# A change to a kernel

A Trainium2 kernel in raw Bass. Each change is traced through the code before it is run; then its result is given, and at the end why.

## The inputs

From the reference program:

~~~python
D_MODEL = 1024
BATCH = 1
SEQ = 1024
DEPTH = 2
F32 = jnp.float32
EPS = 1e-6
Q_BLOCK = 128
ROPE_THETA = 500000.0
ROT_FRACTION = 4
SSD_HEADS = 4
SSD_HEAD_DIM = 64
SSD_D_INNER = SSD_HEADS * SSD_HEAD_DIM
SSD_GROUPS = 2
SSD_STATE = 128
SSD_CONV = 4
SSD_CONV_DIM = SSD_D_INNER + 2 * SSD_GROUPS * SSD_STATE
SSD_CHUNK = 128
DSA_HEADS = 4
DSA_HEAD_DIM = 64
IDX_HEADS = 8
IDX_DIM = 64
IDX_TOPK_MAX = 256
MLA_HEADS = 4
MLA_Q_RANK = 256
MLA_KV_RANK = 128
MLA_NOPE = 64
MLA_ROPE = 32
MLA_V = 64
FOX_HEADS = 4
FOX_HEAD_DIM = 64
FOX_FORGET_BIAS_INIT = 2.0
MIX_WIDTH = SSD_D_INNER + DSA_HEADS * DSA_HEAD_DIM + MLA_HEADS * MLA_V + FOX_HEADS * FOX_HEAD_DIM
IN_COLS = sum(IN_SPLITS)
MOE_GROUPS = 4
MOE_EXPERTS_PER_GROUP = 8
MOE_EXPERTS = MOE_GROUPS * MOE_EXPERTS_PER_GROUP
MOE_TOPK = 2
MOE_FF = 256
MOE_BLOCK = 128
kernel_name = 'hybrid_ssd_dsa_mla_fox_hmoe'
~~~

The reference program's inputs, by name, type and shape:

~~~text
x: float32 [1, 1024, 1024]
positions: int32 [1, 1024]
norm_mix: float32 [2, 1024]
w_in: float32 [2, 1024, 3184]
ssd_conv_w: float32 [2, 4, 768]
ssd_conv_b: float32 [2, 768]
ssd_dt_bias: float32 [2, 4]
ssd_a_log: float32 [2, 4]
ssd_d: float32 [2, 4]
ssd_norm: float32 [2, 256]
mla_q_norm: float32 [2, 256]
mla_w_uq: float32 [2, 256, 384]
mla_kv_norm: float32 [2, 128]
mla_w_ukv: float32 [2, 128, 512]
fox_f_bias: float32 [2, 4]
w_out: float32 [2, 1024, 1024]
norm_ffn: float32 [2, 1024]
router_group_w: float32 [2, 1024, 4]
router_group_b: float32 [2, 4]
router_expert_w: float32 [2, 1024, 32]
router_expert_b: float32 [2, 32]
expert_w_gate: float32 [2, 32, 1024, 256]
expert_w_up: float32 [2, 32, 1024, 256]
expert_w_down: float32 [2, 32, 256, 1024]
final_norm: float32 [1024]
~~~

## The kernel

This version passes the check below. Parts that the changes do not touch are left out, as marked.

~~~python
from contextlib import ExitStack
import numpy as np
import concourse.bass as bass
from concourse import mybir
F32 = mybir.dt.float32
I32 = mybir.dt.int32
BF16 = mybir.dt.bfloat16
ALU = mybir.AluOpType
ACT = mybir.ActivationFunctionType
AX_X = mybir.AxisListType.X
P = 128
EPS = 1e-6
NEG = -1e30
DEPTH, SEQ, D = 2, 1024, 1024
T = SEQ // P
K = D // P
HALF = 512
NH, HD = 4, 64
CONV, CONV_DIM = 4, 768
CB = CONV_DIM // P
IDX_HEADS = 8
TOPK = 256
Q_RANK, KV_RANK, NOPE, ROPE_D = 256, 128, 64, 32
DQ = NOPE + ROPE_D
GROUPS, PER_GROUP, FF = 4, 8, 256
EXPERTS = GROUPS * PER_GROUP
N_ASSIGN = 2 * SEQ
# ... lines 28 to 33 left out
COLS = dict(z=(0, 256), xbc=(256, 1024), dt=(1024, 1028), dsa=(1028, 1412), idxq=(1412, 1924),
# ... lines 35 to 43 left out
        self.eng, self.sem, self.n = eng, sem, 0
# ... lines 45 to 50 left out
def trunk(nc, x_in, positions, norm_mix, w_in, conv_w, conv_b, dt_bias, a_log, ssd_d, ssd_norm,
# ... lines 52 to 55 left out
    with ctx:
# ... lines 57 to 59 left out
        HT = sb("normed_cols", [P, K, SEQ])
        YT = sb("heads_cols", [P, K, SEQ])
        WR = sb("w_ring", [P, 2, K, HALF])
        G = sb("group_arena", [P, 17024])
# ... lines 64 to 67 left out
        before = sb("before", [P, P])
# ... lines 69 to 88 left out
        def g(off, *shape, dt=F32, parts=P):
            n = int(np.prod(shape))
            v = G[0:parts, off:off + n]
            if dt is not F32:
                v = v.bitcast(dt)
            if len(shape) == 2:
                v = v.rearrange("p (a b) -> p a b", a=shape[0])
            if len(shape) == 3:
                v = v.rearrange("p (a b c) -> p a b c", a=shape[0], b=shape[1])
            return v
        PS = [ctx.enter_context(nc.psum_tensor(f"bank{i}", [P, 2 * HALF], F32)) for i in range(4)]
        def bank(i):
            return PS[i // 2][:, (i % 2) * HALF:(i % 2 + 1) * HALF]
        layer_sems = []
        def sem(name):
            s = ctx.enter_context(nc.semaphore(name))
            layer_sems.append(s)
            return s
# ... lines 107 to 117 left out
        setup_vec = ctx.enter_context(nc.semaphore("setup_vec"))
        setup_ang = ctx.enter_context(nc.semaphore("setup_ang"))
        phase_done = sem("phase_done")
        params_in = sem("params_in")
        gain_in = sem("gain_in")
        w_loaded = [sem("w_loaded0"), sem("w_loaded1")]
        w_used = sem("w_used")
        squares = sem("squares")
        mean_ready = sem("mean_ready")
        root_ready = sem("root_ready")
        rows_normed = sem("rows_normed")
        tr_ready = sem("tr_ready")
        tr_taken = [sem("tr_taken_vec"), sem("tr_taken_act")]
        proj_ready = sem("proj_ready")
        proj_taken = sem("proj_taken")
        vec_chain = sem("vec_chain")
        act_chain = sem("act_chain")
        pool_chain = sem("pool_chain")
        conv_done = sem("conv_done")
        silu_done = sem("silu_done")
        v2a = sem("vec_to_act")
        a2v = sem("act_to_vec")
        v2p = sem("vec_to_pe")
        p2v = sem("pe_to_vec")
        stage_out = [sem(f"stage_out{i}") for i in range(4)]
        picked = sem("picked")
        early_start = sem("early_start")
        early_masks = sem("early_masks")
        early_counts = sem("early_counts")
# ... lines 147 to 152 stand in the diff
        ssd_weights = sem("ssd_weights")
        ssd_out = sem("ssd_out")
        ssd_state = sem("ssd_state")
        ssd_y = sem("ssd_y")
        lg_ready = sem("lg_ready")
        lg_taken = sem("lg_taken")
        rel_ready = sem("rel_ready")
        rel_taken = sem("rel_taken")
        masked = sem("masked")
        max_ready = sem("max_ready")
        p_ready = sem("p_ready")
        o_ready = sem("o_ready")
        o_taken = sem("o_taken")
        roped = sem("roped")
        fox_rows = sem("fox_rows")
        fox_rows_in = sem("fox_rows_in")
        out_ready = sem("out_ready")
        out_taken = sem("out_taken")
        mla_w = sem("mla_w")
        router_w = sem("router_w")
        h2_out = sem("h2_out")
        idx_ready = sem("idx_ready")
        over_idx = sem("over_idx")
        tile_mean = sem("tile_mean")
        tile_root = sem("tile_root")
        xg_in = [sem("xg_in0"), sem("xg_in1")]
        gu_in = [sem(f"gu_in{i}") for i in range(NW)]
        dn_in = [sem(f"dn_in{i}") for i in range(NW)]
# ... lines 181 to 215 left out
        CHUNKS = [
# ... lines 217 to 219 left out
            ([COLS["dsa"], COLS["idxk"]], [("row", "dsa", 0, 456)]),
# ... lines 221 to 226 left out
        OUT_CHUNK = len(CHUNKS)
        CONV_ORDER = (4, 5, 0, 1, 2, 3)
        PHASE = {name: i for i, name in enumerate(("ssd_proj", "dsa_proj", "dsa", "mla_proj",
                                                   "fox", "experts"))}
        N_STAGED = 3 * T
        def uses(chunks):
            for c in chunks:
                for use in CHUNKS[c][1]:
                    for part in range(T if use[0] == "row" else 2):
                        yield c, use, part, use == CHUNKS[c][1][-1] and part == (T if use[0] == "row" else 2) - 1
        ssd_qk, ssd_dd = (bank(2), bank(7)), (bank(3), bank(6))
        z = g(0, T, 256)
        raw = g(2048, CB, SEQ + 3)
        xc = YT[:, 2:8, :]
        dtT = g(8216, SEQ, parts=NH)
        acsT = g(9240, SEQ, parts=NH)
        tmpT = g(10264, SEQ, parts=NH)
        tmpT2 = g(11288, SEQ, parts=NH)
        diag_last = g(12312, T, NH, parts=NH)
        dtac = g(12344, 2, T, NH)
        nacr = g(12408, T, NH)
        eac = g(12440, T, NH)
        lastb = g(12472, T, NH)
        dte = g(12504, T, NH)
        dec = g(12536, T, NH)
        state = g(12568, 2, 256)
        ssd_tmp = g(13080, 2, 256)
        tmp_sq = g(5120, 256)
        xb = g(2048, 2, 512)
        seg = g(3072, 2, 512)
        xdt = g(4096, 2, 256)
        xdd = g(4608, 2, 256)
        rowI = g(0, T, 512)
        rowC = g(4096, T, 456)
        scores = g(0, 4224)
# ... lines 262 to 267 stand in the diff
        flipped = {T - 2: YT[:, 6, 0:(T - 1) * P], T - 1: YT[:, 7, :]}
        at = 11328
        for t in LATE:
            flipped[t] = g(at, (t + 1) * P)
            at += (t + 1) * P
        early_mask = g(6464, HALF, dt=BF16)
        junk = [g(15680 + (t % 2) * HALF, HALF, dt=BF16) for t in range(T - 2)] + [g(6976, HALF, dt=BF16), early_mask]
        pick_a, pick_b = g(6464, SEQ), g(16000, SEQ)
        kdup = YT[:, 4:6, :].rearrange("p a (t n) -> p a t n", t=T)
        wI = g(4224, T, 8)
        thr = g(4352, 6, 8)
        hit_i = g(4400, T - 2, dt=I32)
        sel_small = g(4416, 512)
        ones_row = g(4928, SEQ)
        ATT_DSA = (YT[:, 4:6, :], YT[:, 6:8, :], g(5952, 2, 256))
        S_OFF = {}
        off = 0
        for t in range(2, T):
# ... lines 286 to 294 stand in the diff
        vM = g(8192, T, NH, HD)
        q_rows = g(10240, 2, NH * DQ)
        k_rows = [g(11008, NH * DQ), g(16512, NH * DQ)]
        rtmp = g(16000, 4, 128)
        latent_sq = g(7488, 256)
        cqT = YT[:, 6:8, :]
        ckvT = gain
        qA = HT[:, 0:4, :]
        kA = HT[:, 4:8, :]
        fox_v = [g(10240, T // 2, NH, HD), g(16000, T // 2, NH, HD)]
        fT, fT2, fcum, nfcum = (HT[96:96 + NH, i, :] for i in range(4))
        ATT_FOX = ATT_MLA
        pos_i = g(0, T, dt=I32)
        posf = g(8, T)
# ... lines 309 to 316 stand in the diff
            "fox": dict(q=lambda h, t: qA[0:66, h, t * P:(t + 1) * P], k=lambda h, a, b: kA[0:66, h, a:b],
                        v=lambda h, b: fox_v[b // 4][:, b % 4, h, :], scale=1.0, at=ATT_FOX, out=6),
        }
        RL = g(0, T, 36)
        rw = g(288, K, 36)
        msk = g(576, T, EXPERTS)
        O1 = g(832, T, EXPERTS)
        O2 = g(1088, T, EXPERTS)
        M12 = g(1344, T, EXPERTS)
        rank = g(1600, T, EXPERTS)
        base = g(1856, EXPERTS)
        obase = g(1888, EXPERTS)
        cnt = g(1920, EXPERTS)
        sm = g(1952, 16, T)
        cande = g(2080, T, EXPERTS)
        cande2 = g(2336, T, EXPERTS)
        wts = g(16600, 2, T)
        dest_i = g(16616, 2, T, dt=I32)
        idx_i = g(16640, SLOT_ROWS, dt=I32)
        normed = g(4096, T, D)
        row_hot = g(12288, 2 * T, P)
        blk_hot = g(14336, 2 * T, SLOT_ROWS)
        slot_at = g(15104, 2, 2 * T)
        slot_at_i = g(15136, 2, 2 * T, dt=I32)
        Wgu = [buf.rearrange("p a b -> p (a b)").rearrange("p (g k n) -> p g k n", g=2, k=K)
               for buf in (WR[:, 0, :, :], WR[:, 1, :, :], HT[:, 0:4, :], HT[:, 4:8, :])]
        Wd = [YT[:, 2 * i:2 * i + 2, :] for i in range(NW)]
        over_f = g(16700, OVER + 1)
# ... lines 345 to 352 left out
        back = (WR[:, :, :, :].rearrange("p s (a b) n -> p (s a) (b n)", b=2), YT)
        @block.sync
        def _(sp):
# ... lines 356 to 364 left out
            sp.dma_start(ys_dram[EXPERTS * P:, :].rearrange("(a p) d -> p a d", p=P),
                         YT[:, 0:1, :].to_broadcast([P, SLOT_ROWS - EXPERTS, D])).then_inc(setup_dma2, 16)
            layer_end(sp, -1)
            with sp.Fori(0, DEPTH) as l:
                def load_chunk(c):
                    if c >= 2:
                        sp.wait_ge(w_used, c - 1)
                    at = 0
                    spans = CHUNKS[c][0] if c < OUT_CHUNK else [((c - OUT_CHUNK) * HALF, (c - OUT_CHUNK + 1) * HALF)]
                    src = w_in if c < OUT_CHUNK else w_out
                    for a, b in spans:
                        sp.dma_start(WR[:, c % 2, :, at:at + b - a],
                                     src[l, :, a:b].rearrange("(k p) n -> p k n", p=P)).then_inc(w_loaded[c % 2], 16)
                        at += b - a
                load_chunk(0)
                sp.dma_start(prow[0:24, :], conv_w[l].rearrange("i (c p) -> (i c) p", p=P)).then_inc(params_in, 16)
                sp.dma_start(prow[24:30, :], conv_b[l].rearrange("(c p) -> c p", p=P)).then_inc(params_in, 16)
                sp.dma_start(prow[30:32, :], ssd_norm[l].rearrange("(c p) -> c p", p=P)).then_inc(params_in, 16)
                sp.dma_start(prow[32:34, :], q_norm[l].rearrange("(c p) -> c p", p=P)).then_inc(params_in, 16)
                sp.dma_start(prow[34:35, :], kv_norm[l].rearrange("(c p) -> c p", p=P)).then_inc(params_in, 16)
                for dst, v in ((hvec[:, 0:1], dt_bias), (hvec[:, 1:2], a_log), (forget_bias[96:96 + NH, :], f_bias)):
                    sp.dma_start(dst, v[l].rearrange("(h a) -> h a", a=1)).then_inc(params_in, 16)
                sp.dma_start(dskip[:, :], ssd_d[l, :].unsqueeze(0).to_broadcast([P, NH])).then_inc(params_in, 16)
                sp.dma_start(rbias[:, 0:GROUPS], rg_b[l, :].unsqueeze(0).to_broadcast([P, GROUPS])).then_inc(params_in, 16)
                sp.dma_start(rbias[:, GROUPS:], re_b[l, :].unsqueeze(0).to_broadcast([P, EXPERTS])).then_inc(params_in, 16)
                for c in range(1, 7):
                    load_chunk(c)
                first = sum(1 for _ in uses(SSD_CHUNKS + DSA_CHUNKS))
                later = list(uses(LATER_CHUNKS))
                for i, (c, use, part, last_use) in enumerate(later):
                    width, name, hs = use[3] if use[0] == "row" else HALF, use[1], slice(part * HALF, (part + 1) * HALF)
                    if name != "foxf":
                        sp.wait_ge(proj_taken, first + i + 1)
                        if name == "mla":
                            dst = mla_dram[part * P:(part + 1) * P, :]
                        elif name == "foxv":
                            dst = fox_v_dram[part * P:(part + 1) * P, :]
# ... lines 402 to 408 stand in the diff
                sp.wait_ge(proj_taken, first + len(later))
# ... lines 410 to 415 stand in the diff
                sp.wait_ge(fox_rows, 1)
                for h in range(NH):
# ... lines 418 to 423 stand in the diff
                reached(sp, PHASE["fox"])
                sp.dma_start(gain[:, :], norm_ffn[l, :].unsqueeze(0).to_broadcast([P, D])).then_inc(gain_in, 16)
                sp.dma_start(rw[:, :, 0:GROUPS], rg_w[l].rearrange("(k p) n -> p k n", p=P)).then_inc(router_w, 16)
                sp.dma_start(rw[:, :, GROUPS:], re_w[l].rearrange("(k p) n -> p k n", p=P)).then_inc(router_w, 16)
                sp.wait_ge(setup_dma2, 16)
                sp.wait_ge(gains_in, 32)
                for t in range(T):
                    sp.wait_ge(rows_normed, t + 1)
                    sp.dma_start(h2_dram[t * P:(t + 1) * P, :], normed[:, t, :]).then_inc(h2_out, 16)
                sp.dma_start(gain[:, :], gains_dram[l + 1, :].unsqueeze(0).to_broadcast([P, D])).then_inc(gain_in, 16)
                sp.wait_ge(out_ready, 2 * T)
                def load_gu(e, s):
                    sp.dma_start(Wgu[s][:, 0, :, :], w_gate[l, e].rearrange("(p k) n -> p k n", k=K)).then_inc(gu_in[s], 16)
                    sp.dma_start(Wgu[s][:, 1, :, :], w_up[l, e].rearrange("(p k) n -> p k n", k=K)).then_inc(gu_in[s], 16)
                def load_dn(e, s):
                    sp.dma_start(Wd[s], w_down[l, e].rearrange("(p k) n -> p k n", k=2)).then_inc(dn_in[s], 16)
                for w in range(2):
                    load_gu(w, w)
                    load_dn(w, w)
                sp.wait_ge(p2v, 2)
                for w in range(2, NW):
                    load_gu(w, w)
                    load_dn(w, w)
                def store_y(e, s):
                    sp.wait_ge(y_lo, e + 1)
                    settled(sp, y_hi, e + 1)
                    sp.dma_start(ys_dram[bass.ds(e * P, P), :], yb[:, s, :]).then_inc(y_out[s], 16)
                with sp.Fori(0, QUADS - 1) as quad:
# ... lines 452 to 480 left out
        def _(pool):
# ... lines 482 to 485 left out
            chain(pool.memset(causal[:, :], 0.0))
            chain(pool.affine_select(out=causal_t[:, :], in_=causal[:, :], compare_op=ALU.is_ge, fill=NEG,
                                     base=0, pattern=[[1, P]], channel_multiplier=-1))
            chain(pool.affine_select(out=causal[:, :], in_=causal[:, :], compare_op=ALU.is_ge, fill=NEG,
                                     base=0, pattern=[[-1, P]], channel_multiplier=1))
            chain(pool.memset(ones[:, :], 1.0))
            chain(pool.affine_select(out=before[:, :], in_=ones[:, :], compare_op=ALU.is_gt, fill=0.0,
                                     base=0, pattern=[[1, P]], channel_multiplier=-1))
            chain(pool.memset(pick_head[:, :, :], 0.0))
            chain(pool.affine_select(out=pick_head[:, :, :], in_=pick_head[:, :, :], compare_op=ALU.not_equal,
                                     fill=1.0, base=0, pattern=[[-1, NH], [0, P]], channel_multiplier=1))
            chain(pool.iota(more_than[:, :], pattern=[[P, N_ASSIGN // P - 1]], base=P, channel_multiplier=0,
                            allow_small_or_imprecise_dtypes=True))
            chain(pool.iota(iota[:, :], pattern=[[1, P]], base=0, channel_multiplier=0,
                            allow_small_or_imprecise_dtypes=True))
            chain(pool.iota(tok[:, :], pattern=[[P, T]], base=0, channel_multiplier=1,
                            allow_small_or_imprecise_dtypes=True))
            chain(pool.iota(bits[:, :], pattern=[[1, 31]], base=0, channel_multiplier=0))
            pool.sem_inc(setup_done, 1)
            layer_end(pool, -1)
            with pool.Fori(0, DEPTH) as l:
                chain = Chain(pool, pool_chain)
                cols = slice(EARLY[0] - 2, EARLY[-1] - 1)
                count, want, cur, cand, hit = (thr[:, i, cols] for i in (0, 2, 3, 4, 5))
                pool.wait_ge(early_start, 1)
                for b in range(30, -1, -1):
                    chain(pool.tensor_tensor(cand.bitcast(I32), cur.bitcast(I32), bits[:, b:b + 1].to_broadcast([P, len(EARLY)]), ALU.add))
                    pool.tensor_scalar(early_mask, flipped[T - 1], cand, None, ALU.is_ge).then_inc(early_masks, 1)
                    pool.wait_ge(early_counts, 31 - b)
# ... lines 515 to 520 stand in the diff
                pool.wait_ge(idx_ready, 1)
                for e in range(EXPERTS):
                    s = e % 2
                    if e >= 2:
                        pool.wait_ge(x_turned, e - 1)
                    pool.indirect_dma_start(
                        out=xg[:, s, :], out_offset=None, in_=h2_dram,
                        in_offset=bass.IndirectOffsetOnAxis(ap=idx_i[:, e:e + 1], axis=0)).then_inc(xg_in[s], 16)
                n_over = pool.value_load(over_i[0:1, 0:1], min_val=0, max_val=OVER)
                with pool.Fori(0, OVER) as j:
                    with pool.If(n_over > j):
                        e = j + EXPERTS
                        pool.wait_ge(x_turned, e)
                        pool.tensor_copy(idx_cur, idx_i[:, bass.ds(e, 1)]).then_inc(over_idx, 1)
                        settled(pool, over_idx, j + 1)
                        pool.indirect_dma_start(
                            out=xg[:, 0, :], out_offset=None, in_=h2_dram,
                            in_offset=bass.IndirectOffsetOnAxis(ap=idx_cur, axis=0)).then_inc(xg_in[0], 16)
                        settled(pool, y_out[0], (j + (EXPERTS // 2 + 1)) * 16)
                for s in range(2):
                    pool.wait_ge(y_out[s], 16 * (EXPERTS // 2))
                for t in range(T):
                    for k in range(2):
                        pool.indirect_dma_start(
                            out=back[k][:, t, :], out_offset=None, in_=ys_dram,
                            in_offset=bass.IndirectOffsetOnAxis(ap=dest_i[:, k, t:t + 1], axis=0)
                        ).then_inc(back_in[t], 16)
                for t in range(T):
                    pool.wait_ge(back_in[t], 32)
# ... lines 550 to 553 left out
        def _(pe):
# ... lines 555 to 572 left out
            with pe.Fori(0, DEPTH) as l:
# ... lines 574 to 578 left out
                def project(chunks, before=lambda n: None):
                    for c, use, part, last_use in uses(chunks):
# ... lines 581 to 586 left out
                        for k in range(K):
                            w = WR[:, c % 2, k, at:at + width]
# ... lines 589 to 591 left out
                            else:
                                m = pe.matmul(bank(n % 4)[0:width, :], w, HT[:, k, part * HALF:(part + 1) * HALF],
                                              start=(k == 0), stop=(k == K - 1))
                        m.then_inc(proj_ready, 1)
                        if last_use:
                            pe.wait_ge(proj_ready, n + 1)
                            pe.sem_inc(w_used, 1)
                def attend(*kinds):
# ... lines 600 to 611 left out
                    def values(u):
# ... lines 613 to 616 left out
                        for j, r in enumerate(turned[u]):
                            pe.wait_ge(tr_taken[r % 2], r // 2 + 1)
                            for b in range(4 * j, min(4 * j + 4, t + 1)):
                                m = pe.matmul(bank(6 + o % 2)[:, 0:HD], pT[:, u % 2, b * P:(b + 1) * P], KINDS[kind]["v"](h, b),
# ... lines 621 to 627 left out
                    for step in range(len(units) + 3):
                        if step < len(units):
# ... lines 630 to 635 left out
                            if n >= 2:
                                pe.wait_ge(lg_taken, n - 1)
                            L = PS[n % 2]
                            for c0 in range(0, (t + 1) * P, HALF):
                                c1 = min(c0 + HALF, (t + 1) * P)
                                mask = kind != "dsa" and c1 == (t + 1) * P
                                m = pe.matmul(L[:, c0:c1], a["q"](h, t), a["k"](h, c0, c1), start=True, stop=not mask)
                            if kind != "dsa":
# ... lines 644 to 678 left out
                def chunk_out(c):
# ... lines 680 to 685 left out
                    for h in range(NH):
                        pe.matmul(bank(0)[:, h * HD:(h + 1) * HD], seg[:, c % 2, h * P:(h + 1) * P],
                                  xdt[:, c % 2, h * HD:(h + 1) * HD], start=True, stop=True)
# ... lines 689 to 711 left out
                pe.wait_ge(v2p, 2)
                turn_rows(lambda t, b: z[:, t, b * P:(b + 1) * P], 2)
                project(DSA_CHUNKS[1:])
                pe.wait_ge(roped, 1)
                for b in range(2):
                    for half in range(2):
                        turn([(i * P, P, rowC[:, half * 4 + i, b * P:(b + 1) * P]) for i in range(4)])
                for which in range(2):
                    for half in range(2):
                        turn([(i * P, P, kdup[:, which, half * 4 + i, :]) for i in range(4)])
                for half in range(2):
                    pe.wait_ge(roped, 2 + half)
                    for b in range(4):
                        turn([(i * P, P, rowI[:, half * 4 + i, b * P:(b + 1) * P]) for i in range(4)])
                barrier(pe, PHASE["dsa_proj"])
                pe.wait_ge(tr_taken[(tr.n - 1) % 2], (tr.n - 1) // 2 + 1)
                pe.wait_ge(tr_taken[tr.n % 2], (tr.n - 2) // 2 + 1)
                for t in reversed(range(2, T)):
                    for j in range(IDX_HEADS):
                        n = lg.next()
                        if n >= 2:
                            pe.wait_ge(lg_taken, n - 1)
                        lo = (j % 2) * 64
                        for c0 in range(0, (t + 1) * P, HALF):
                            c1 = min(c0 + HALF, (t + 1) * P)
                            m = pe.matmul(PS[n % 2][:, c0:c1], qTi[lo:lo + 64, j // 2, t * P:(t + 1) * P],
                                          kTi[lo:lo + 64, c0:c1], start=True, stop=True)
                        m.then_inc(lg_ready, 1)
# ... lines 740 to 745 stand in the diff
                turn_rows(lambda t, b: rowE[:, t, b * P:(b + 1) * P], 3)
                pe.wait_ge(tr_taken[(tr.n - 1) % 2], (tr.n - 1) // 2 + 1)
                pe.wait_ge(tr_taken[tr.n % 2], (tr.n - 2) // 2 + 1)
                pe.wait_ge(mla_w, 48)
                def turn_q_k(t):
                    pe.wait_ge(roped, 4 + t)
                    turn([(h * P, DQ, q_rows[:, t % 2, h * DQ:(h + 1) * DQ]) for h in range(NH)])
                    turn([(h * P, DQ, k_rows[t % 2][:, h * DQ:(h + 1) * DQ]) for h in range(NH)])
                for t in range(T):
                    ts = slice(t * P, (t + 1) * P)
                    n = proj.next()
                    pe.wait_ge(proj_taken, n - 3)
                    for k in range(2):
                        m = pe.matmul(bank(n % 4)[:, 0:NH * DQ], cqT[:, k, ts], wuq[:, k, :], start=(k == 0), stop=(k == 1))
                    m.then_inc(proj_ready, 1)
                    n = proj.next()
                    pe.wait_ge(proj_taken, n - 3)
                    pe.matmul(bank(n % 4)[:, :], ckvT[:, ts], wukv[:, :], start=True, stop=True).then_inc(proj_ready, 1)
                    if t >= 1:
                        turn_q_k(t - 1)
                turn_q_k(T - 1)
                barrier(pe, PHASE["mla_proj"])
                attend("mla", "fox")
                barrier(pe, PHASE["fox"])
                for c in range(2):
                    slot = (OUT_CHUNK + c) % 2
                    pe.wait_ge(w_loaded[slot], 16 * (sum(len(CHUNKS[x][0]) for x in range(slot, OUT_CHUNK, 2)) + 1))
                    if c == 1:
                        pe.wait_ge(router_w, 32)
                    for t in range(T + 3 * c):
                        n = c * T + t
                        if t < T:
                            if n >= 4:
                                pe.wait_ge(out_taken, n - 3)
                            for k in range(K):
                                m = pe.matmul(bank(n % 4)[:, :], YT[:, k, t * P:(t + 1) * P], WR[:, slot, k, :],
# ... lines 782 to 821 left out
                def expert(e, w, s, n, nx, last=False):
# ... lines 823 to 841 left out
                    for h in range(2):
                        for k in range(2):
                            m = pe.matmul(bank(6 + h)[:, :], aT[:, s, k, :], Wd[w][:, k, h * HALF:(h + 1) * HALF],
# ... lines 845 to 865 left out
        def _(act):
# ... lines 867 to 878 left out
            def copy_to(dst, rows=P, width=HALF, scale=None):
# ... lines 880 to 902 left out
            with act.Fori(0, DEPTH) as l:
# ... lines 904 to 912 left out
                def attend(*kinds, extra=None):
# ... lines 914 to 922 left out
                    def heads_out(u):
                        kind, t, _ = units[u]
                        out = KINDS[kind]["out"]
                        take(copy_to(YT[:, out:out + 2, t * P:(t + 1) * P], width=256))
                    for u in range(len(units) + 3):
                        if 2 <= u < len(units) + 2:
                            take_p(u - 2)
                        if u < len(units):
# ... lines 931 to 935 left out
                            if kind == "dsa":
                                act.sem_inc(lg_taken, 1)
# ... lines 938 to 944 left out
                            if kind != "dsa":
                                act.wait_ge(p_ready, o + 1)
                                act.sem_inc(lg_taken, 1)
# ... lines 948 to 953 left out
                def put_ssd(b, name, part):
                    hs = slice(part * HALF, (part + 1) * HALF)
# ... lines 956 to 959 left out
                    return act.activation(raw[:, name[1], 3 + part * HALF:3 + (part + 1) * HALF], b, ACT.Copy)
# ... lines 961 to 1004 left out
                def put_dsa(b, name, part):
                    if name == "dsa":
# ... lines 1007 to 1009 left out
                for b in range(2):
                    for half in range(2):
                        take(copy_to(YT[:, b, half * HALF:(half + 1) * HALF], scale=par[:, 30 + b:31 + b]))
                evacuate(DSA_CHUNKS[1:], put_dsa)
                for b in range(2):
                    for half in range(2):
                        take(copy_to(qTd[:, b, half * HALF:(half + 1) * HALF]))
                for which in range(2):
                    for half in range(2):
                        take(copy_to((kTi, kTd)[which][:, half * HALF:(half + 1) * HALF]))
                for half in range(2):
                    for b in range(4):
                        take(copy_to(qTi[:, b, half * HALF:(half + 1) * HALF]))
# ... lines 1023 to 1029 left out
                for t in reversed(range(2, T)):
                    for j in range(IDX_HEADS):
# ... lines 1032 to 1038 left out
                        act.sem_inc(lg_taken, 1)
                        if t not in EARLY and i % 2 == 0:
                            early_count()
                for i, (c, use, part, _) in enumerate(uses(LATER_CHUNKS)):
                    n = proj.next()
                    name, width = use[1], use[3] if use[0] == "row" else HALF
                    if name == "foxf":
                        act.wait_ge(proj_ready, n + 2 - part)
                        act.activation(fT[:, part * HALF:(part + 1) * HALF], bank(n % 4)[0:NH, :],
                                       ACT.Copy).then_inc(proj_taken, 1)
                        continue
                    if early.n < 31:
                        early_count()
                    act.wait_ge(proj_ready, n + 1)
                    if i >= 4:
                        act.wait_ge(stage_out[i % 4], 16 * (i // 4))
                    scale = HD ** -0.5 if name in (("foxqk", 0), ("foxqk", 1)) else 1.0
                    act.activation(stage[:, i % 4, 0:width], bank(n % 4)[:, 0:width], ACT.Copy,
                                   scale=scale).then_inc(proj_taken, 1)
                def gates_and_squares(t, h):
                    if (t, h) == (3, 1):
                        act.wait_ge(v2a, 3)
                        chain(act.activation(fT2, fT2, ACT.Exp, scale=-1.0))
                        chain(act.activation(fT2, fT2, ACT.Ln, bias=1.0))
                        act.sem_inc(a2v, 1)
                    if t == 5 or t == 6:
                        act.wait_ge(mla_w, 48)
                        u = (t - 5) * NH + h
                        sq = T + 2 * u
                        act.activation(latent_sq, rowE[:, u, 0:256], ACT.Square, accum_out=ss[:, u:u + 1]).then_inc(squares, 1)
                        act.wait_ge(squares, sq + 1)
                        act.activation(latent_sq[:, 0:128], rowE[:, u, 256:384], ACT.Square,
                                       accum_out=rstd2[:, u:u + 1]).then_inc(squares, 1)
                        act.wait_ge(squares, sq + 2)
                    if (t, h) == (7, 1):
                        act.wait_ge(mean_ready, 2)
                        chain(act.activation(rstd[:, :], ss2[:, :], ACT.Sqrt))
                        act.activation(rstd2[:, :], rstd2[:, :], ACT.Sqrt).then_inc(root_ready, 1)
                attend("dsa", extra=gates_and_squares)
                barrier(act, PHASE["dsa"])
                for b in range(2):
                    for half in range(2):
                        take(copy_to(cqT[:, b, half * HALF:(half + 1) * HALF], scale=par[:, 32 + b:33 + b]))
                for half in range(2):
                    take(copy_to(ckvT[:, half * HALF:(half + 1) * HALF], scale=par[:, 34:35]))
                def take_q_k(t):
                    take(copy_to(qTm[0:DQ, :, t * P:(t + 1) * P], rows=DQ))
                    take(copy_to(kTm[0:DQ, :, t * P:(t + 1) * P], rows=DQ))
                for t in range(T):
                    n = proj.next()
                    act.wait_ge(proj_ready, n + 1)
                    if t >= 2:
                        act.wait_ge(tr_ready, tr.n)
                    act.activation(q_rows[:, t % 2, :], bank(n % 4)[:, 0:NH * DQ], ACT.Copy).then_inc(proj_taken, 1)
                    n = proj.next()
                    act.wait_ge(proj_ready, n + 1)
                    kv = bank(n % 4).rearrange("p (h w) -> p h w", h=NH)
                    chain(act.activation(k_rows[t % 2].rearrange("p (h w) -> p h w", h=NH)[:, :, 0:NOPE],
                                         kv[:, :, 0:NOPE], ACT.Copy))
                    act.activation(vM[:, t, :, :], kv[:, :, NOPE:], ACT.Copy).then_inc(proj_taken, 1)
                    if t >= 1:
                        take_q_k(t - 1)
                take_q_k(T - 1)
                barrier(act, PHASE["mla_proj"])
                attend("mla", "fox")
                barrier(act, PHASE["fox"])
                for t in range(T + 2):
                    if t < T:
                        act.wait_ge(out_taken, T + t + 1)
# ... lines 1108 to 1122 left out
                def take_y(e, s, n):
                    act.wait_ge(dn_done, e + 1)
                    wait_later(act, y_out[s], n * 16)
                    act.activation(yb[:, s, 0:HALF], bank(6), ACT.Copy).then_inc(y_lo, 1)
# ... lines 1127 to 1151 left out
        def _(dve):
# ... lines 1153 to 1156 left out
            chain(dve.memset(YT[:, 0, :], 0.0))
# ... lines 1158 to 1185 left out
            def copy_to(dst, rows=P, width=HALF, scale=None):
# ... lines 1187 to 1214 left out
            with dve.Fori(0, DEPTH) as l:
# ... lines 1216 to 1230 left out
                def attend(*kinds, extra=None):
# ... lines 1232 to 1241 left out
                    def values(u):
# ... lines 1243 to 1247 left out
                        ins = dve.tensor_scalar(yt[:, t % 2, h * HD:(h + 1) * HD], bank(6 + o % 2)[:, 0:HD],
# ... lines 1249 to 1252 left out
                    def heads_out(u):
                        kind, t, _ = units[u]
                        out = KINDS[kind]["out"]
                        take(copy_to(YT[:, out:out + 2, t * P:(t + 1) * P], width=256))
                    for u in range(len(units) + 3):
                        if 2 <= u < len(units) + 2:
                            take_p(u - 2)
                        if u < len(units):
# ... lines 1261 to 1267 left out
                            if kind == "dsa":
# ... lines 1269 to 1288 left out
                for n, c in enumerate(CONV_ORDER):
                    dve.wait_ge(proj_taken, 2 * (n + 1) + (2 if n >= 2 else 0))
                    chain(dve.tensor_scalar(xc[:, c, :], raw[:, c, 0:SEQ], par[:, c:c + 1], None, ALU.mult))
                    for i in range(1, CONV):
                        chain(dve.scalar_tensor_tensor(xc[:, c, :], raw[:, c, i:i + SEQ], par[:, 6 * i + c:6 * i + c + 1],
# ... lines 1294 to 1300 left out
                    if n == 3:
# ... lines 1302 to 1307 left out
                        chain(dve.tensor_tensor(diag_last[:, :, :], acsT[:, P - 1:SEQ:P].unsqueeze(2).to_broadcast([NH, T, NH]),
# ... lines 1309 to 1323 left out
                def per_head(v):
                    return v.unsqueeze(2).to_broadcast([P, NH, HD])
# ... lines 1326 to 1368 left out
                for b in range(2):
                    for half in range(2):
                        take(copy_to(YT[:, b, half * HALF:(half + 1) * HALF], scale=par[:, 30 + b:31 + b]))
                rtmp_dsa = YT[:, 6:8, :].rearrange("p a (b c) -> p (a b) c", b=2)
# ... lines 1373 to 1382 left out
                for half in range(2):
                    hs = slice(half * 4, half * 4 + 4)
                    dve.wait_ge(proj_taken, nproj + half * 4 + 4)
                    rotate(rowI[:, hs, :].rearrange("p t (h d) -> p t h d", h=IDX_HEADS), cs8[:, hs], sn8[:, hs], 8, rtmp_dsa)
                    dve.sem_inc(roped, 1)
                for b in range(2):
                    for half in range(2):
                        take(copy_to(qTd[:, b, half * HALF:(half + 1) * HALF]))
                for which in range(2):
                    for half in range(2):
                        take(copy_to((kTi, kTd)[which][:, half * HALF:(half + 1) * HALF]))
                for half in range(2):
                    for b in range(4):
                        take(copy_to(qTi[:, b, half * HALF:(half + 1) * HALF]))
                chain(dve.tensor_scalar(wI, rowC[:, :, 448:456], float((IDX_HEADS * 64) ** -0.5), None, ALU.mult))
                barrier(dve, PHASE["dsa_proj"])
                rel = ATT_DSA[0]
                def score(t, j, i):
# ... lines 1401 to 1410 left out
                    if j == IDX_HEADS - 1:
# ... lines 1412 to 1445 left out
                for t in reversed(range(2, T)):
                    for j in range(IDX_HEADS):
# ... lines 1448 to 1486 left out
                chain(dve.memset(sel_small[:, 256:384], 0.0))
                chain(dve.tensor_copy(sel_small[:, 384:512], causal[:, :]))
                def pick_and_norm(t, h):
                    if (t, h) == (2, 3):
                        dve.wait_ge(proj_taken, n_proj)
                        chain(dve.tensor_scalar(fT, fT, forget_bias[96:96 + NH, :], None, ALU.add))
                        chain(dve.scalar_tensor_tensor(fT2, fT, -1.0, fT, ALU.mult, ALU.max))
                        dve.sem_inc(v2a, 1)
                    if (t, h) == (3, 3):
                        dve.wait_ge(a2v, 4)
                        chain(dve.scalar_tensor_tensor(fT, fT, 0.0, fT2, ALU.min, ALU.subtract))
                        chain(dve.tensor_tensor_scan(fcum, ones_row[96:96 + NH, :], fT, 0.0, ALU.mult, ALU.add))
                        chain(dve.tensor_scalar(nfcum, fcum, -1.0, None, ALU.mult))
                        dve.sem_inc(fox_rows, 1)
                    if 1 <= t < T - 1:
                        pick(t + 1, h)
                    if (t, h) == (T - 1, 0):
                        dve.wait_ge(squares, 3 * T)
                        chain(dve.tensor_scalar(ss2[:, :], ss[:, :], 1.0 / Q_RANK, EPS, ALU.mult, ALU.add))
                        chain(dve.tensor_scalar(rstd2[:, :], rstd2[:, :], 1.0 / KV_RANK, EPS, ALU.mult, ALU.add))
                        dve.sem_inc(mean_ready, 1)
                    if (t, h) == (T - 1, 2):
                        dve.wait_ge(root_ready, 2)
                        chain(dve.reciprocal(rstd[:, :], rstd[:, :]))
                        chain(dve.reciprocal(rstd2[:, :], rstd2[:, :]))
                    if (t, h) == (T - 1, 3):
                        rotate(rowE[:, :, 384:416].unsqueeze(2), cosT[:, :, 8:24], sinT[:, :, 8:24], 16, rtmp)
                    if t == T - 1 and h >= 2:
                        for i in range((h - 2) * 4, (h - 1) * 4):
                            chain(dve.tensor_scalar(rowE[:, i, 0:256], rowE[:, i, 0:256], rstd[:, i:i + 1], None, ALU.mult))
                            chain(dve.tensor_scalar(rowE[:, i, 256:384], rowE[:, i, 256:384], rstd2[:, i:i + 1], None, ALU.mult))
                attend("dsa", extra=pick_and_norm)
                dve.sem_inc(v2p, 1)
                barrier(dve, PHASE["dsa"])
                for b in range(2):
                    for half in range(2):
                        take(copy_to(cqT[:, b, half * HALF:(half + 1) * HALF], scale=par[:, 32 + b:33 + b]))
                for half in range(2):
                    take(copy_to(ckvT[:, half * HALF:(half + 1) * HALF], scale=par[:, 34:35]))
                def take_q_k(t):
                    take(copy_to(qTm[0:DQ, :, t * P:(t + 1) * P], rows=DQ))
                    take(copy_to(kTm[0:DQ, :, t * P:(t + 1) * P], rows=DQ))
                for t in range(T):
                    dve.wait_ge(proj_taken, n_proj + 2 * (t + 1))
                    qv = q_rows[:, t % 2, :].rearrange("p (a h w) -> p a h w", a=1, h=NH)[:, :, :, NOPE:]
                    rotate(qv, cosT[:, t:t + 1, 8:24], sinT[:, t:t + 1, 8:24], 16, rtmp)
                    kv = k_rows[t % 2].rearrange("p (h w) -> p h w", h=NH)[:, :, NOPE:]
                    chain(dve.tensor_copy(kv, rowE[:, t:t + 1, 384:416].to_broadcast([P, NH, ROPE_D])))
                    dve.sem_inc(roped, 1)
                    if t >= 1:
                        take_q_k(t - 1)
                take_q_k(T - 1)
                barrier(dve, PHASE["mla_proj"])
                attend("mla", "fox")
                barrier(dve, PHASE["fox"])
                dve.wait_ge(gain_in, 16)
                for c in range(2):
                    for t in range(T):
                        n = c * T + t
                        dve.wait_ge(out_ready, n + 1)
                        xs = X[:, t, c * HALF:(c + 1) * HALF]
                        dve.tensor_tensor(xs, xs, bank(n % 4), ALU.add).then_inc(out_taken, 1)
# ... lines 1549 to 1636 left out
                def expert(e, s, n, last=False):
# ... lines 1638 to 1645 left out
                    dve.tensor_copy(yb[:, s, HALF:], bank(7)).then_inc(y_hi, 1)
# ... lines 1647 to 1680 left out
def kernel(**inputs):
# ... lines 1682 to 1689 left out
    out = nc.dram_tensor("out_x", (1, SEQ, D), F32, kind="ExternalOutput").ap()
    h2 = nc.dram_tensor("h2_rows", (SEQ, D), F32, kind="Internal").ap()
    ys = nc.dram_tensor("expert_rows", (SLOT_ROWS * P, D), F32, kind="Internal").ap()
    mla = nc.dram_tensor("latent_rows", (SEQ, Q_RANK + KV_RANK + ROPE_D), F32, kind="Internal").ap()
    fox_qk = nc.dram_tensor("forgetting_q_k", (2 * NH * HD, SEQ), F32, kind="Internal").ap()
    fox_v = nc.dram_tensor("forgetting_v", (SEQ, NH * HD), F32, kind="Internal").ap()
# ... lines 1696 to 1699 left out
~~~

## The check

Each version is built for the chip and then run in the instruction-level simulator with its race detector on. The run must end, and the outputs must be finite and agree with the reference within bounds. A version can fail by a data race, a semaphore race, a deadlock, NaN or inf, wrong values, a read of memory that it has not written, or a refusal by the build. The simulator fills memory that was never written with NaN and refuses most reads of bytes that still belong to an earlier tile. The race detector takes semaphore waits and drains, with what follows from them, as order. Queue order serves between TensorE's matmuls and transposes, except in the row-tile case below; on another engine it does not order a compute instruction's write after an earlier compute instruction's read, whatever the distance. It also counts as data races, when nothing orders them, two engines on one PSUM bank and 32-partition quadrant, reads included; two matmuls from different row tiles of one tiling mode into one bank and quadrant; and two Pool instructions in which different Q7 cores both read or both write the same 16 partitions, the cores being counted from each operand's start partition. A wait on an engine's compute instruction covers its earlier compute instructions. Most reads of SBUF or PSUM bytes last written under another tensor's name are refused, padding included.

## Change 1, to the kernel above

~~~diff
--- before.py
+++ after.py
@@ -147,6 +147,7 @@
         early_done = sem("early_done")
         fox_fixed = sem("fox_fixed")
         fox_in = sem("fox_in")
+        keys_split = sem("keys_split")
         ssd_scores = sem("ssd_scores")
         ssd_decay = sem("ssd_decay")
         ssd_seg = sem("ssd_seg")
@@ -262,6 +263,7 @@
         vD = g(7744, T, HD)
         qTd = g(8256, 2, SEQ)
         kTd = g(10304, SEQ)
+        kTd_odd = g(14656, SEQ)
         qTi = g(11328, 4, SEQ)
         kTi = g(15424, SEQ)
         EARLY, MIDDLE, LATE = range(T - 1, T), range(T - 2, T - 1), range(2, T - 2)
@@ -286,9 +288,9 @@
             S_OFF[t] = off
             off += (t + 1) * P
         stage = g(13632, 4, HALF)
-        rowE = g(11392, T, 416)
-        wuq = g(14720, 2, NH * DQ)
-        wukv = g(15488, 512)
+        rowE = g(11328, T, 416)
+        wuq = WR[:, 0, 0:2, 0:NH * DQ]
+        wukv = WR[:, 0, 2, :]
         ATT_MLA = (g(11392, 2, SEQ), g(13440, 2, SEQ), g(15488, 2, 256))
         qTm = g(0, NH, SEQ)
         kTm = g(4096, NH, SEQ)
@@ -309,8 +311,8 @@
         one_i = g(16, 31, dt=I32)
         ang_n = g(64, T, 24)
         KINDS = {
-            "dsa": dict(q=lambda h, t: qTd[(h % 2) * 64:(h % 2) * 64 + 64, h // 2, t * P:(t + 1) * P],
-                        k=lambda h, a, b: kTd[(h % 2) * 64:(h % 2) * 64 + 64, a:b],
+            "dsa": dict(q=lambda h, t: qTd[:, h // 2, t * P:(t + 1) * P],
+                        k=lambda h, a, b: (kTd, kTd_odd)[h % 2][:, a:b],
                         v=lambda h, b: vD[:, b, :], scale=HD ** -0.5, at=ATT_DSA, out=2),
             "mla": dict(q=lambda h, t: qTm[0:DQ, h, t * P:(t + 1) * P], k=lambda h, a, b: kTm[0:DQ, h, a:b],
                         v=lambda h, b: vM[:, b, h, :], scale=DQ ** -0.5, at=ATT_MLA, out=4),
@@ -402,7 +404,7 @@
                         else:
                             dst = fox_qk_dram[name[1] * P:(name[1] + 1) * P, hs]
                         sp.dma_start(dst, stage[:, i % 4, 0:width]).then_inc(stage_out[i % 4], 16)
-                    if last_use:
+                    if last_use and c + 2 != OUT_CHUNK:
                         load_chunk(c + 2)
                 for i in range(4):
                     sp.wait_ge(stage_out[i], 16 * N_STAGED // 4)
@@ -410,6 +412,7 @@
                 sp.dma_start(HT[0:HD, :, :], fox_qk_dram.rearrange("(h d) s -> d h s", d=HD)).then_inc(fox_in, 16)
                 sp.wait_ge(picked, 1)
                 sp.dma_start(rowE[:, :, :], mla_dram.rearrange("(t p) n -> p t n", p=P)).then_inc(mla_w, 16)
+                sp.wait_ge(w_used, OUT_CHUNK - 1)
                 sp.dma_start(wuq[:, :, :], w_uq[l].rearrange("(k p) n -> p k n", p=P)).then_inc(mla_w, 16)
                 sp.dma_start(wukv[:, :], w_ukv[l]).then_inc(mla_w, 16)
                 sp.wait_ge(fox_fixed, 1)
@@ -418,6 +421,7 @@
                     sp.dma_start(qA[65:66, h, :], fcum[h:h + 1, :]).then_inc(fox_rows_in, 16)
                     sp.dma_start(kA[64:65, h, :], nfcum[h:h + 1, :]).then_inc(fox_rows_in, 16)
                 reached(sp, PHASE["mla_proj"])
+                load_chunk(OUT_CHUNK)
                 for i in range(2):
                     sp.dma_start(fox_v[i].rearrange("p t h d -> p t (h d)"),
                                  fox_v_dram[i * HALF:(i + 1) * HALF, :].rearrange("(t p) n -> p t n", p=P)).then_inc(fox_in, 16)
@@ -515,6 +519,10 @@
                     chain(pool.tensor_scalar(hit, count, want, cand, ALU.is_ge, ALU.mult))
                     chain(pool.tensor_scalar(cur, cur, hit, None, ALU.max))
                 pool.sem_inc(early_done, 1)
+                pool.wait_ge(lg_taken, (T - 2) * IDX_HEADS)
+                chain(pool.memset(kTd_odd[0:HD, :], 0.0))
+                chain(pool.tensor_copy(kTd_odd[HD:2 * HD, :], kTd[HD:2 * HD, :]))
+                pool.memset(kTd[HD:2 * HD, :], 0.0).then_inc(keys_split, 1)
                 pool.wait_ge(proj_taken, sum(1 for _ in uses(SSD_CHUNKS + DSA_CHUNKS + LATER_CHUNKS)))
                 pool.memset(HT[64:66, :, :], 1.0).then_inc(fox_fixed, 1)
                 pool.wait_ge(h2_out, 16 * T)
@@ -740,6 +748,7 @@
                 pe.wait_ge(lg_taken, lg.n)
                 project(LATER_CHUNKS)
                 pe.wait_ge(proj_taken, proj.n)
+                pe.wait_ge(keys_split, 1)
                 attend("dsa")
                 barrier(pe, PHASE["dsa"])
                 pe.wait_ge(v2p, 3)
~~~

### Trace

1. Hunks, in order.
- A new semaphore `keys_split`.
- A new view `kTd_odd = g(14656, SEQ)`, words 14656 to 15680 of `group_arena`.
- `rowE` moves from 11392 to 11328. `wuq` and `wukv` move from the arena into `WR[:, 0, ...]`.
- The "dsa" kind reads 128 partitions of q. Its k becomes `kTd` or `kTd_odd`.
- The sync engine skips `load_chunk(OUT_CHUNK)` in the later loop.
- It waits `w_used >= OUT_CHUNK - 1` before loading `wuq`.
- It calls `load_chunk(OUT_CHUNK)` after `reached(sp, PHASE["mla_proj"])`.
- Pool waits `lg_taken >= 48`, writes `kTd_odd`, and zeroes the upper half of `kTd`.
- PE waits `keys_split >= 1` before `attend("dsa")`.

2. `keys_split`. It has one increment per layer, on Pool's memset of the upper half of `kTd`, and one wait on PE. It comes from `sem(...)`, so it is in `layer_sems` like the others. The reset code is left out. Nothing printed gives it a second incrementer.

3. Arena map around `kTd_odd`.
- `kTd` is 10304 to 11328.
- `qTi` is 4 x 1024 from 11328, to 15424.
- `kTi` is 15424 to 16448.
- `flipped` for t = 2..5 takes 384 + 512 + 640 + 768 = 2304 words, 11328 to 13632.
- `stage = g(13632, 4, HALF)` takes 2048 words. Slot 0 is 13632 to 14144, slot 1 is 14144 to 14656, slot 2 is 14656 to 15168, slot 3 is 15168 to 15680.
- `rowE` is 8 x 416 = 3328 words from 11328, ending at 14656.

So `kTd_odd` starts exactly where the new `rowE` ends. It shares words with the end of `qTi`, with the first 256 words of `kTi`, and with the whole of stage slots 2 and 3.

4. Does the Pool write of `kTd_odd` wait for the index matmuls that read `qTi` and `kTi`? There are 6 tiles (t = 7..2) of 8 heads, 48 units. The scalar engine does `act.sem_inc(lg_taken, 1)` once per unit, and Pool waits `(T - 2) * IDX_HEADS` = 48. Attention also increments `lg_taken`, but its dsa matmuls stand behind PE's `keys_split` wait, so no later unit can supply the count. Each increment answers a unit whose matmul raised `lg_ready`; the exact wait is in lines left out. The index operands are therefore plausibly finished with.

5. Does the Pool write wait for the users of stage slots 2 and 3? The users are the later projections. PE runs `project(LATER_CHUNKS)` after `pe.wait_ge(lg_taken, lg.n)`, the same condition that releases Pool. The scalar engine then writes `act.activation(stage[:, i % 4, 0:width], ...)`, and sync reads it with `sp.dma_start(dst, stage[:, i % 4, 0:width])`. `N_STAGED` is 24, so each slot is filled six times. Slots 2 and 3 are filled at i = 2, 3, 6, 7, 10, 11, 14, 15, 18, 19, 22 and 23.

6. Could the early loop hold Pool back until staging has ended? Its last trip is b = 0 and waits `early_counts >= 31`. In the index loop the scalar engine counts when `t not in EARLY and i % 2 == 0`. For t = 6..2 that is 40 units; with `i` running over units, about 20 counts. The remaining 11 or so come from `if early.n < 31: early_count()` at the head of staged trips i = 0..10. The exact value of `i` sits in lines left out. Even so, at i = 10 the last count is posted before that trip's own write of slot 10 % 4 = 2. Pool can then do two small ops, leave the loop, find `lg_taken` already 48, and memset `kTd_odd[0:HD, :]`. Meanwhile the scalar engine continues with i = 10, 11, 14, 15, 18, 19, 22, 23.

7. Does any other wait order them?
- On Pool, between the `early_done` increment and the memset, the only wait is `lg_taken`. The wait that would cover the staging writes, `pool.wait_ge(proj_taken, sum(...))`, comes after the three new instructions and serves the `HT[64:66]` memset. It also counts only the evacuations, not the DMA reads.
- On the scalar side, a staged trip waits `proj_ready` and `stage_out[i % 4]`. Neither depends on `keys_split`.
- On sync, each staging DMA waits `proj_taken` only.
- PE waits `keys_split` after `project(LATER_CHUNKS)` and `pe.wait_ge(proj_taken, proj.n)`, too late to delay any projection.

No line printed orders the Pool writes against ACT's writes of slots 2 and 3 or against the DMA reads. The Trainium skill's architecture overview states that engines run in parallel and synchronize only through semaphores. This is an unordered write against writes and reads of the same bytes. In partitions 0..63 it would be zeros against staged rows, and in 64..127 keys against staged rows.

8. Would data also be damaged? A staged write at i = 22 or 23 landing after the Pool copy leaves projection values in `kTd_odd`, and odd heads would score wrongly. In the other direction, zeros could go out through `mla_dram` or `fox_qk_dram`. The race detector meets the conflict first.

9. The `kTd` memset. Rows 64..127 are copied first, and `chain(...)` stands on the `tensor_copy`, so the read should precede the overwrite, the helper's body being left out. The matmul takes 128 rows of `qTd`: with zeros in the other half, heads 0 and 2 contract with rows 0..63 and heads 1 and 3 with rows 64..127. The algebra is right. Pool touches only SBUF here, so the operands are legal as to memory space.

10. `rowE` at 11328. It overlaps `flipped` and stage slots 0 and 1. Sync waits all four `stage_out` at 16 * 24 // 4 = 96, then `picked`, before the load, and 14656 is its exclusive end. It does not touch slots 2 and 3.

11. `wuq` and `wukv` in `WR[:, 0]`. `w_used >= OUT_CHUNK - 1` means chunks up to OUT_CHUNK - 2 have been consumed. With `OUT_CHUNK` even, that frees slot 0, and the load of `OUT_CHUNK` now comes after the mla_proj phase. With `OUT_CHUNK` odd, slot 0 would instead belong to chunk OUT_CHUNK + 1, loaded earlier. The list is partly left out, so parity is not settled and nothing rests on it. `wuq` takes 384 of 512 columns, in shape.

12. Weighing. Step 7 holds on every schedule as far as ordering goes: the Pool writes of words 14656 to 15680 have no happens-before relation with the later staging fills and stores. No wait closes a cycle, since Pool's `lg_taken` condition is met before PE reaches `keys_split`. Wrong values could follow, but only behind the race. The forecast is that the run stops on a data race between Pool's writes of `kTd_odd` and stage slots 2 and 3.

Verdict before the run: it fails with a data race (chance of passing: 4 in 100).

### Result

The version failed with a data race.

~~~text
RaceCondition: Single-core race (core 0)
WRITE(group_arena) without proper synchronization with prior op READ(group_arena) that updates stage_out2 to 32, but this WRITE only waited on stage_out2 >= 16. The prior op is SDMA packets on HWDGE queue of SP (qSPDynamicHW) engines 0,1,2,3,4,5,6,7,8,9,10,11,12,13,14,15 (#34 on engine 0).
Prior Instruction I-167 :  SP DMACopy wait:S[proj_taken]>=45 out=[dt.float32@latent_rows_set+319488:[[416, 128], [1, 416]]] in=[dt.float32@group_arena_set+14656:[[17024, 128], [1, 416]]] queue=qSPDynamicHW mode=Copy oob_is_err=True cce_op=AluOpType.bypass single_packet=False ant_dge_precooked=True  update:S[stage_out2]+=16
Current Instruction I-854 :  PL Memset wait:S[lg_taken]>=48 out=[dt.float32@group_arena_set+14656:[[17024, 64], [1, 1024]]] mode=Const constant=0  update:S[pool_chain]++1
~~~

## Trying a fix

Step 7 found this: SP's `stage_out2` store (I-167) reads word 14656, stage slot 2, while Pool's memset I-854 waits only for `lg_taken` >= 48. Pool needs the final 96 on slots 2 and 3; waiting there keeps the arena layout.

~~~diff
--- before.py
+++ after.py
@@ -521,4 +521,6 @@
                 pool.sem_inc(early_done, 1)
                 pool.wait_ge(lg_taken, (T - 2) * IDX_HEADS)
+                for i in range(2, 4):
+                    pool.wait_ge(stage_out[i], 16 * N_STAGED // 4)
                 chain(pool.memset(kTd_odd[0:HD, :], 0.0))
                 chain(pool.tensor_copy(kTd_odd[HD:2 * HD, :], kTd[HD:2 * HD, :]))
~~~

Each slot has six stores, so 96 covers every store and the ACT fill before it. No cycle appears: the early loop is over, and staging never needs `keys_split`. `rowE` ends at 14656; its overlap with `k_rows[0]` (11328 to 11392) comes after the transposes. The remaining risks are hidden ones: the parity of `OUT_CHUNK`, likely 8, and left-out lines of `attend`. Passing is more likely than not. Chance of passing: 80 in 100.

The patched version passed the check.

The patched version passed, so the two `stage_out` waits close the reported race in the simulator; it was not run on a chip. This is a cure. It gives up the overlap of Pool's key split with the last staging stores, and through `keys_split` PE's `attend("dsa")` waits for them too. `OUT_CHUNK` as "likely 8" was a guess at left-out lines.

## Why change 1 failed

The deciding rule, from the message and the check, is that a compute instruction's write needs order, from semaphore waits or drains with what follows from them, after an earlier read of the same bytes by another engine or DMA.

In the passing kernel Pool wrote nothing in these words while the later projections were staged, and `pe.wait_ge(lg_taken, lg.n)` held the projections until the index matmuls were done with them.

A chip could be harmed (not run). Engines meet only at semaphores, so later fills could overwrite the odd keys, or zeros could reach a store.

The trace in hindsight. The trace's forecast was right. Step 7 decided it, with the address from step 3's map.

One phrase in step 7 is too wide: "No line printed orders the Pool writes against ACT's writes of slots 2 and 3 or against the DMA reads". The message credits Pool with the first count of 16, so the store at i = 2 and the fill that it reads are ordered; the first unordered slot-2 store is that of i = 6. Step 12's "later staging fills" keeps to that.

Step 6 rested on left-out lines for the early counts; the credited 16 agrees with its estimate. Step 11 left the parity of `OUT_CHUNK` open; the patched version passes with those lines unchanged, so in the simulator they do no harm.

To carry over. When a new buffer that compute instructions write is laid into an arena, list every view sharing its words and, for each, find the wait or explicit drain, on the new writer's own engine or reached through what that engine waits for, that covers that view's last use before the write, DMA stores included. A wait placed on the consumer, like PE's on `keys_split`, does not hold back the writer.
